# A change to a kernel

A Trainium2 kernel in Tile. Each change is traced through the code before it is run; then its result is given, and at the end why.

## The inputs

From the reference program:

~~~python
D_MODEL = 2048
BATCH = 1
SEQ = 256
DEPTH = 2
CHUNK = 64
Q_BLOCK = 128
N_MIXERS = 2
N_ATTN_LAYERS = (DEPTH + 1) // 2
N_GDN_LAYERS = DEPTH // 2
RMS_EPS = 1e-6
DIFF_HEADS = D_MODEL // 256
DIFF_HEAD_DIM = 128
DIFF_QK_DIM = 2 * DIFF_HEADS * DIFF_HEAD_DIM
DIFF_V_DIM = DIFF_HEADS * 2 * DIFF_HEAD_DIM
LAMBDA_STD = 0.1
GDN_HEAD_DIM = 128
GDN_QK_HEADS = D_MODEL // 128
GDN_V_HEADS = 2 * GDN_QK_HEADS
GDN_REPEAT = GDN_V_HEADS // GDN_QK_HEADS
GDN_KEY_DIM = GDN_QK_HEADS * GDN_HEAD_DIM
GDN_VALUE_DIM = GDN_V_HEADS * GDN_HEAD_DIM
GDN_CONV = 4
GDN_IN_DIM = 2 * GDN_KEY_DIM + 2 * GDN_VALUE_DIM + 2 * GDN_V_HEADS
D_FF = ((8 * D_MODEL // 3 + 127) // 128) * 128
FFN_CONV = 3
kernel_name = 'hybrid_diffattn_gdn_convffn'
_drawn_inputs = setup_inputs
def setup_inputs(seed: int = 0) -> dict:
    key = jax.random.key(seed)
    ks = jax.random.split(key, 24)
    f32 = jnp.float32
    def nrm(k, shape, scale):
        return jax.random.normal(k, shape, dtype=f32) * scale
    def gain(k, shape):
        return 1.0 + 0.02 * jax.random.normal(k, shape, dtype=f32)
    na, nb = N_ATTN_LAYERS, N_GDN_LAYERS
    dt = jnp.exp(jax.random.uniform(ks[16], (nb, GDN_V_HEADS), dtype=f32,
                                    minval=math.log(0.001), maxval=math.log(0.1)))
    return {
        'x': nrm(ks[0], (BATCH, SEQ, D_MODEL), 1.0),
        'mixer_norm': gain(ks[1], (DEPTH, D_MODEL)),
        'ffn_norm': gain(ks[2], (DEPTH, D_MODEL)),
        'diff_w_qkv': nrm(ks[3], (na, D_MODEL, 2 * DIFF_QK_DIM + DIFF_V_DIM), D_MODEL ** -0.5),
        'diff_q_norm': gain(ks[4], (na, DIFF_HEAD_DIM)),
        'diff_k_norm': gain(ks[5], (na, DIFF_HEAD_DIM)),
        'diff_lambda_q1': nrm(ks[6], (na, DIFF_HEAD_DIM), LAMBDA_STD),
        'diff_lambda_k1': nrm(ks[7], (na, DIFF_HEAD_DIM), LAMBDA_STD),
        'diff_lambda_q2': nrm(ks[8], (na, DIFF_HEAD_DIM), LAMBDA_STD),
        'diff_lambda_k2': nrm(ks[9], (na, DIFF_HEAD_DIM), LAMBDA_STD),
        'diff_subln': gain(ks[10], (na, 2 * DIFF_HEAD_DIM)),
        'diff_w_o': nrm(ks[11], (na, DIFF_V_DIM, D_MODEL), DIFF_V_DIM ** -0.5),
        'gdn_w_in': nrm(ks[12], (nb, D_MODEL, GDN_IN_DIM), D_MODEL ** -0.5),
        'gdn_conv_w': nrm(ks[13], (nb, GDN_CONV, 2 * GDN_KEY_DIM + GDN_VALUE_DIM), GDN_CONV ** -0.5),
        'gdn_A_log': jnp.log(jax.random.uniform(ks[14], (nb, GDN_V_HEADS), dtype=f32, minval=1.0, maxval=16.0)),
        'gdn_dt_bias': dt + jnp.log(-jnp.expm1(-dt)),
        'gdn_norm': gain(ks[15], (nb, GDN_HEAD_DIM)),
        'gdn_w_out': nrm(ks[17], (nb, GDN_VALUE_DIM, D_MODEL), GDN_VALUE_DIM ** -0.5),
        'ffn_w_up': nrm(ks[18], (DEPTH, D_MODEL, 2 * D_FF), D_MODEL ** -0.5),
        'ffn_conv_w': nrm(ks[19], (DEPTH, FFN_CONV, 2 * D_FF), FFN_CONV ** -0.5),
        'ffn_conv_b': nrm(ks[20], (DEPTH, 2 * D_FF), 0.02),
        'ffn_w_down': nrm(ks[21], (DEPTH, D_FF, D_MODEL), D_FF ** -0.5),
    }
def setup_inputs(seed=0):
    import zlib
    import numpy as np
    out = dict(_drawn_inputs(seed))
    spreads = {}
    factors = {'ffn_norm': 3.095,
     'diff_q_norm': 3.875,
     'diff_k_norm': 3.379,
     'diff_subln': 3.268,
     'gdn_norm': 6.932,
     'ffn_conv_b': 3.174}
    for name, (base, spread) in spreads.items():
        noise = np.random.default_rng([zlib.crc32(name.encode()), seed]).standard_normal(out[name].shape)
        drawn = base * np.exp(spread * noise) if base else spread * noise
        out[name] = __import__('jax').numpy.asarray(drawn.astype(out[name].dtype))
    for name, factor in factors.items():
        out[name] = (out[name] * factor).astype(out[name].dtype)
    return out
~~~

## The kernel

This version passes the check below. Parts that the changes do not touch are left out, as marked.

~~~python
import math
from collections import deque
from contextlib import ExitStack
import concourse.bass as bass
import concourse.tile as tile
from concourse import mybir
F32 = mybir.dt.float32
F32R = mybir.dt.float32r
AF = mybir.ActivationFunctionType
ALU = mybir.AluOpType
AX = mybir.AxisListType
PSUM = bass.MemoryType.PSUM
DATA = mybir.DependencyInfo(mybir.DependencyClass.Sync, mybir.DependencyReason.DATA)
P = 128
T = 256
D = 2048
KD = D // P
EPS = 1e-6
CK = 4
LNEXP = "natural_log_exp_and_others"
class Trunk:
    def __init__(self, ctx, tc):
        self.tc, self.nc = tc, tc.nc
        nc = self.nc
        self.bg = deque()
        self.cp = ctx.enter_context(tc.tile_pool(name="cp", bufs=1))
        self.wp = ctx.enter_context(tc.tile_pool(name="wp", bufs=2))
        self.sp = ctx.enter_context(tc.tile_pool(name="sp", bufs=2))
        self.dps = ctx.enter_context(tc.tile_pool(name="dps", bufs=2, space=PSUM))
        self.dr = ctx.enter_context(tc.tile_pool(name="dr", bufs=1, space=bass.MemoryType.DRAM))
        self.mps = ctx.enter_context(tc.tile_pool(name="mps", bufs=4, space=PSUM))
        self.ones = self.cp.tile([P, P], F32, tag="ones", name="ones")
        nc.vector.memset(self.ones, 1.0)
        self.eps = self.cp.tile([P, 1], F32, tag="eps", name="eps")
        nc.vector.memset(self.eps, EPS)
        self.x = self.cp.tile([P, KD, T], F32, tag="x", name="x")
        self.hs = self.cp.tile([P, KD * 2 * T], F32R, tag="h", name="h")
        self.h = self.rows(self.hs, KD)
        self.onesr = self.cp.tile([P, P], F32R, tag="onesr", name="onesr")
        nc.vector.tensor_copy(self.onesr, self.ones)
        self.squares = []
        self.ss = None
        nc.scalar.preload_act_table_set(LNEXP)
    def rows(self, t, n):
        return [t[:, k * 2 * T:(k + 1) * 2 * T].rearrange("p (i t) -> p i t", i=2) for k in range(n)]
    def mp(self):
        return self.mps.tile([P, 512], F32, tag="mp", name="mp")
    def spawn(self, gen):
        self.bg.append(gen)
    def tick(self):
        for g in list(self.bg):
            if next(g, self) is self:
                self.bg.remove(g)
    def weights(self, ap):
        nc = self.nc
        nk, n = ap.shape[1:]
        def tile_(tag, dt, bufs):
            t = self.wp.tile([P, CK * T], dt, tag=tag, name=tag, bufs=bufs)
            return t[:, :nk * n].rearrange("p (k n) -> p k n", n=n)
        raw, hi, lo = tile_("raw", F32, 3), tile_("whi", F32R, 4), tile_("wlo", F32R, 4)
        nc.sync.dma_start(raw, ap)
        nc.scalar.copy(hi, raw)
        nc.vector.tensor_tensor(lo, raw, hi.bitcast(F32), ALU.subtract)
        return hi, lo
    def chunks(self, kt, ck, first=0):
        c = [(k, min(ck, kt - k)) for k in range(0, kt, ck)]
        return [(0, first), (first, c[0][1] - first)] + c[1:] if first else c
    def banks(self):
        return self.dps.tile([P, 2, 2 * T], F32, tag="ps", name="ps")
    def dense(self, w, kt, acts, tiles=2, lead=0, wide=True):
        nc = self.nc
        ps = self.banks()
        n = 2 * T if wide else T
        for k0, nk in self.chunks(kt, CK, lead):
            hi, lo = self.weights(w[:, k0:k0 + nk, :])
            steps = [(k, c) for k in range(nk) for c in range(tiles)]
            if k0 + nk == kt:
                steps = [(k, c) for c in range(tiles) for k in range(nk)]
            for k, c in steps:
                a = acts(k0 + k)
                first, last = k0 + k == 0, k0 + k == kt - 1
                s = slice(c * P, (c + 1) * P)
                nc.tensor.matmul(ps[:, c, :n], hi[:, k, s], self.turns(a[:, :n // T, :]), start=first, stop=False)
                nc.tensor.matmul(ps[:, c, :T], lo[:, k, s], self.turns(a[:, :1, :]), start=False, stop=last and wide)
                if not wide:
                    nc.tensor.matmul(ps[:, c, :T], hi[:, k, s], self.turns(a[:, 1:, :]), start=False, stop=last)
            self.tick()
        return ps
    def turns(self, a):
        return a.rearrange("p i (q j) -> p i j q", q=2)
    def halves(self, ps):
        return [ps[:, :, i * T:(i + 1) * T].rearrange("p c (j q) -> p c q j", q=2) for i in range(2)]
    def merge(self, ps, u, pool=None):
        nc = self.nc
        n = u.shape[1]
        main, small = self.halves(ps[:, :n])
        v = "p c (q j) -> p c q j"
        if pool is None:
            r = self.rstd.rearrange("p (q j) -> p q j", q=2).unsqueeze(1).to_broadcast([P, n, 2, P])
            nc.vector.tensor_tensor(u.rearrange(v, q=2), main, r, ALU.mult)
            return
        t = pool.tile([P, 2, T], F32, tag="mt", name="mt", bufs=2)[:, :n]
        nc.scalar.copy(t.rearrange(v, q=2), small)
        nc.vector.tensor_tensor(u.rearrange(v, q=2), main, t.rearrange(v, q=2), ALU.add)
        nc.vector.tensor_tensor(u, u, self.rstd.unsqueeze(1).to_broadcast([P, n, T]), ALU.mult)
    def dense_tok(self, w, kt, acts):
        nc = self.nc
        ps = self.banks()
        for k0, nk in self.chunks(kt, CK // 2):
            hi, lo = self.weights(w[:, k0:k0 + nk, :])
            for k in range(nk):
                a = acts(k0 + k)
                first, last = k0 + k == 0, k0 + k == kt - 1
                for c in range(2):
                    ah, al = (a[:, i, c * P:(c + 1) * P] for i in range(2))
                    wh, wl = self.turns(hi[:, k:k + 1, :]), self.turns(lo[:, k:k + 1, :])
                    nc.tensor.matmul(ps[:, c, :], ah, wh, start=first, stop=False)
                    nc.tensor.matmul(ps[:, c, :], ah, wl, start=False, stop=False)
                    nc.tensor.matmul(ps[:, c, :], al, wh, start=False, stop=last)
            self.tick()
        return ps
    def h_acts(self, k):
        return self.h[k]
    def norm_tile(self, k, gcol):
        nc = self.nc
        xt = self.x[:, k, :]
        hi, lo = self.h[k][:, 0, :], self.h[k][:, 1, :]
        nc.scalar.mul(hi, xt, gcol)
        nc.vector.scalar_tensor_tensor(lo, xt, gcol, hi.bitcast(F32), ALU.mult, ALU.subtract)
        self.squares.append(k)
    def add_squares(self):
        nc = self.nc
        for k in self.squares:
            if self.ss is None:
                self.ss = self.sp.tile([P, T], F32, tag="ss", name="ss", bufs=1)
                nc.scalar.square(self.ss, self.x[:, k, :])
                continue
            sq = self.sp.tile([P, T], F32, tag="sq", name="sq", bufs=2)
            nc.scalar.square(sq, self.x[:, k, :])
            nc.vector.tensor_tensor(self.ss, self.ss, sq, ALU.add)
        self.squares = []
    def norm_stat(self, wait=1):
        nc = self.nc
        r = self.sp.tile([P, T + 2], F32, tag="rstd", name="rstd", bufs=1)
        self.rstd, self.rstdc = r[:, :T], r[:, T:]
        for _ in range(wait):
            yield
        self.add_squares()
        yield
        self.add_squares()
        ss, self.ss = self.ss, None
        ps = self.mp()
        nc.tensor.matmul(ps[:, :T], self.ones, ss, start=True, stop=True)
        for c in range(2):
            nc.tensor.matmul(ps[:, T + c:T + c + 1], ss[:, c * P:(c + 1) * P], self.ones[:, :1], start=True, stop=True)
        m = self.sp.tile([P, T + 2], F32, tag="sq", name="ms", bufs=2)
        nc.vector.tensor_scalar(m, ps[:, :T + 2], 1.0 / D, EPS, ALU.mult, ALU.add)
        nc.scalar.activation(r, m, AF.Ln)
        nc.scalar.activation(r, r, AF.Exp, scale=-0.5)
        nc.vector.tensor_tensor(m, m, r, ALU.mult)
        nc.vector.tensor_tensor(m, m, r, ALU.mult)
        nc.vector.tensor_scalar(m, m, -0.5, 1.5, ALU.mult, ALU.add)
        nc.vector.tensor_tensor(r, r, m, ALU.mult)
    def lnexp(self, inst):
        p = self.nc.scalar.preload_act_table_set(LNEXP)
        self.tc.add_manual_dep(p.ins, inst.ins.name, DATA)
        return self.tc.issue_after(p.ins)
    def conv(self, out, u, taps, bias):
        nc = self.nc
        n = len(taps)
        if bias is None:
            nc.scalar.mul(out, u, taps[n - 1])
        else:
            nc.scalar.activation(out, u, AF.Identity, bias=bias, scale=taps[n - 1])
        for j in range(1, n):
            nc.vector.scalar_tensor_tensor(
                out[:, j:], u[:, :T - j], taps[n - 1 - j], out[:, j:], ALU.mult, ALU.add)
    def rsqrt(self, out, ps, n):
        nc = self.nc
        nc.scalar.activation(out, ps, AF.Ln, bias=self.eps, scale=1.0 / n)
        nc.scalar.activation(out, out, AF.Exp, scale=-0.5)
    def split(self, out, a):
        self.nc.scalar.copy(out[:, 0], a)
        self.nc.vector.tensor_tensor(out[:, 1], a, out[:, 0].bitcast(F32), ALU.subtract)
    def total(self, out, parts):
        n = len(parts)
        for i, p in enumerate(parts):
            for j in range(2):
                last = self.nc.tensor.matmul(out, self.onesr, self.pairs(p[:, j]), start=i + j == 0, stop=i + j == n)
        return last
    def pairs(self, a):
        return a.rearrange("p c t -> p t c") if len(a.shape) == 3 else a.rearrange("p (c t) -> p t c", c=2)
    def apart(self, ps):
        return ps.rearrange("p (t c) -> p c t", c=2)
    def add_x(self, k, n, ps, wide=True):
        x = self.x[:, k:k + n, :].rearrange("p c (q j) -> p c q j", q=2)
        for part in self.halves(ps)[:1 + wide]:
            self.nc.vector.tensor_tensor(x, part, x, ALU.add)
    def add_out(self, blk, ps, done, wide=True):
        self.add_x(2 * blk, 2, ps, wide)
        if done:
            for c in range(2):
                done(2 * blk + c)
            self.add_squares()
    def project(self, w, kt, acts, done, final=False):
        n = KD // 2
        for b in range(n):
            ps = self.dense(w[b], kt, acts)
            if b < n - final:
                self.add_out(b, ps, done)
                continue
            for c in range(2):
                k = 2 * b + c
                self.add_x(k, 1, ps[:, c:c + 1])
                done(k)
    def ffn(self, w_up, w_down, nj, cols_ap, done, final=False):
        nc = self.nc
        self.spawn(self.norm_stat())
        with self.tc.tile_pool(name="fp", bufs=1) as fp:
            cols = fp.tile([P, 8 * nj + 64], F32, tag="fcols", name="fcols")[:, :8 * nj]
# ... lines 221 to 223 left out
            rows = self.rows(fp.tile([P, nj * 2 * T], F32R, tag="ac", name="ac"), nj)
            for j in range(nj):
                ps = self.dense(w_up[j], KD, self.h_acts)
                c = []
                u = fp.tile([P, 2, T], F32, tag="u", name="u", bufs=2)
                self.merge(ps, u, fp)
                for half in range(2):
                    o = fp.tile([P, T], F32, tag=f"cv{half}", name="cv", bufs=2)
                    c4 = [cols[:, t, half, j:j + 1] for t in range(4)]
                    self.conv(o, u[:, half, :], c4[:3], c4[3])
                    c.append(o)
                nc.scalar.activation(c[1], c[1], AF.Silu)
                a = c[0]
                nc.vector.tensor_tensor(a, c[0], c[1], ALU.mult)
                ac = rows[j]
                self.split(ac, a)
                acts.append(ac)
            self.project(w_down, nj, lambda k: acts[k], done, final)
    def attention(self, w_qk, w_v, w_o, nh, dist_ap, ident_ap, qg, kg, lvec, sub, start, done, lambda_init):
        nc, mp = self.nc, self.mp
        with self.tc.tile_pool(name="at", bufs=1) as at:
            self.spawn(self.norm_stat(3))
            qgs = at.tile([P, 1], F32, tag="qgs", name="qgs")
            subs = at.tile([P, 2], F32, tag="subs", name="subs")
            lp = at.tile([P, 2], F32, tag="lp", name="lp")
            nlam = at.tile([P, 1], F32, tag="nlam", name="nlam")
            dist = at.tile([P, 384], F32, tag="dist", name="dist")
            ident = at.tile([P, P], F32, tag="ident", name="ident")
            rng = [slice(0, P), slice(P, 384)]
            def prepare():
                for _ in range(5):
                    yield
                nc.sync.dma_start(dist, dist_ap)
                nc.sync.dma_start(ident, ident_ap)
                nc.vector.tensor_scalar(qgs, qg, P ** -0.5, None, ALU.mult)
                nc.vector.tensor_scalar(subs, sub, 1.0 - lambda_init, None, ALU.mult)
                for i in range(2):
                    nc.vector.tensor_tensor(
                        lp[:, i:i + 1], lvec[:, 2 * i:2 * i + 1], lvec[:, 2 * i + 1:2 * i + 2], ALU.mult)
                yield
                pl = mp()
                nc.tensor.matmul(pl[:, :2], self.ones, lp, start=True, stop=True)
                nc.scalar.activation(lp, pl[:, :2], AF.Exp)
                nc.vector.tensor_scalar(nlam, lp[:, 1:2], lp[:, 0:1], -lambda_init, ALU.subtract, ALU.add)
            self.spawn(prepare())
            def squares(r):
                sq = at.tile([P, 2, T], F32, tag="sq", name="sq", bufs=2)
                nc.scalar.square(sq, r)
                sp = at.tile([P, 2, 2, T], F32R, tag="sqp", name="sqp", bufs=3)
                self.split(sp, sq)
                return sp
            def normed(ps, gain):
                r = at.tile([P, 2, T], F32, tag="qkr", name="qkr", bufs=3)
                self.merge(ps, r, at)
                sq = squares(r)
                qn = at.tile([P, 2, T], F32, tag="qkn", name="qkn", bufs=4)
                def go():
                    yield
                    pn = mp()
                    self.total(pn, [sq])
                    ri = at.tile([P, 2, T], F32, tag="ri", name="ri", bufs=2)
                    self.rsqrt(ri, self.apart(pn), P)
                    nc.vector.scalar_tensor_tensor(qn, r, gain, ri, ALU.mult, ALU.mult)
                return qn, go()
            def weigh(h, qn, kn, go, aT):
                yield from go
                yield
                slope = 2.0 ** (-8.0 * (h + 1) / nh)
                l = at.tile([P, 2, 2], F32, tag="l", name="l", bufs=2)
                pr = []
                for s in range(2):
                    sc = mp()
                    nc.tensor.matmul(sc[:, rng[0]], qn[:, s, :P], kn[:, s, :P], start=True, stop=True)
                    nc.tensor.matmul(sc[:, rng[1]], qn[:, s, P:], kn[:, s, :], start=True, stop=True)
                    t = at.tile([P, 384], F32, tag="sc", name="sc", bufs=4)
                    nc.vector.scalar_tensor_tensor(t, dist, -slope, sc[:, :384], ALU.mult, ALU.add)
                    nm = at.tile([P, 2], F32, tag="nm", name="nm", bufs=4)
                    for c in range(2):
                        nc.vector.tensor_reduce(nm[:, c:c + 1], t[:, rng[c]], AX.X, ALU.max, negate=True)
                        nc.scalar.activation(t[:, rng[c]], t[:, rng[c]], AF.Exp, bias=nm[:, c:c + 1],
                                             accum_out=l[:, s, c:c + 1])
                    pr.append(t)
                nc.vector.reciprocal(l, l)
                nc.vector.tensor_scalar(l[:, 1, :], l[:, 1, :], nlam, None, ALU.mult)
                for c in range(2):
                    a, b = pr[0][:, rng[c]], pr[1][:, rng[c]]
                    nc.vector.tensor_scalar(a, a, l[:, 0, c:c + 1], None, ALU.mult)
                    nc.vector.scalar_tensor_tensor(a, b, l[:, 1, c:c + 1], a, ALU.mult, ALU.add)
                yield
                yield
                pt = mp()
                for i in range(3):
                    nc.tensor.transpose(pt[:, i * P:(i + 1) * P], pr[0][:, i * P:(i + 1) * P], ident)
                nc.vector.tensor_copy(aT, pt[:, :384])
            outs = []
            def values(h, v, aT):
# ... lines 320 to 330 left out
                ri = at.tile([P, 2, T], F32, tag="ri", name="ori", bufs=2)
                self.rsqrt(ri[:, 0, :].rearrange("p (c t) -> p c t", c=2), self.apart(pn[:, :T]), 2 * P)
                for e in range(2):
                    on = at.tile([P, T], F32, tag="on", name="on", bufs=2)
                    nc.vector.scalar_tensor_tensor(
                        on, po[:, e * T:(e + 1) * T], subs[:, e:e + 1], ri[:, 0, :], ALU.mult, ALU.mult)
                    ac = at.tile([P, 2, T], F32R, tag=f"ac{h}_{e}", name="ac")
# ... lines 338 to 340 left out
            for h in range(nh):
# ... lines 342 to 345 left out
                aT = at.tile([P, 384], F32, tag=f"aT{h}", name="aT")
                self.spawn(weigh(h, qn, kn, go, aT))
                aTs.append(aT)
            for h in range(0, nh, 2):
                pv = self.dense_tok(w_v[h // 2], KD, self.h_acts)
                v = at.tile([P, 2, 2 * T], F32, tag="v", name="v", bufs=2)
# ... lines 352 to 356 left out
    def await_(self, items, k):
        while len(items) <= k:
            self.tick()
        return items[k]
    def gdn(self, w_gate, w_in, w_z, w_out, nb, hb, gate_ap, const_ap, conv_col, ng, done):
        nc, tc, mp = self.nc, self.tc, self.mp
# ... lines 363 to 365 left out
        gv = 2 * gh
        with tc.tile_pool(name="gd", bufs=1) as gd:
            self.spawn(self.norm_stat())
            con = gd.tile([P, T], F32, tag="con", name="con")
            nc.sync.dma_start(con, const_ap[:, :T])
            ident, mask = con[:, :P], con[:, P:]
            early = gd.tile([P, 2 * T], F32, tag="qs", name="early", bufs=2)
            nc.sync.dma_start(early[:, :P], const_ap[:, T:])
            gp = gd.tile([P, 2, nv], F32, tag="gp", name="gp")
            nc.sync.dma_start(gp, gate_ap)
            TTs, Tas = [], []
            for i in range(2):
                TTs.append(gd.tile([P, 2 * gv, P], F32, tag=f"TT{i}", name="TT"))
                Tas.append(gd.tile([P, 2 * gv, 64], F32, tag=f"Ta{i}", name="Ta"))
# ... lines 380 to 384 left out
            def lin(ps):
                u = gd.tile([P, 2, T], F32, tag="u", name="u", bufs=1)
                self.merge(ps, u)
                return u
            def convs(u, tiles):
                c = gd.tile([P, 2, T], F32, tag="cv", name="cv", bufs=4)
                for i in range(2):
                    self.conv(c[:, i, :], u[:, i, :], [conv_col(t, tiles[i]) for t in range(4)], None)
                nc.scalar.activation(c, c, AF.Silu)
                return c
            def keys(hq, c, cc, b0, res):
                sq = gd.tile([P, 2, T], F32, tag="qs", name="qs", bufs=2)
                nc.scalar.square(sq, c)
                sp = gd.tile([P, 2, 2, T], F32R, tag="qp", name="qp", bufs=1)
                self.split(sp, sq)
                yield
                yield
                while "rows" not in gates:
                    yield
                gc = gates["col"]
                d = gd.tile([P, 2, 384], F32, tag="d", name="d", bufs=2)
                nc.sync.dma_start(d, gates["rows"][2 * hq:2 * hq + 2, :].unsqueeze(0).to_broadcast([P, 2, 384]))
                dv = d[:, :, :T].rearrange("p v (t c) -> p v t c", t=2)
                m4 = mask.unsqueeze(1).unsqueeze(1).to_broadcast([P, 2, 2, P])
                nc.vector.tensor_tensor(dv, dv, m4, ALU.add)
                pn = mp()
                with self.lnexp(self.total(pn, [sp])):
                    self.rsqrt(sq, self.apart(pn), 1)
                    for v in range(2):
                        for t, s in ((1, d[:, v, :P]), (0, d[:, v, P:])):
                            nc.scalar.activation(s, s, AF.Exp, bias=gc[:, t, 2 * hq + v:2 * hq + v + 1])
                nc.vector.tensor_tensor(c, c, sq, ALU.mult)
                q, k = c[:, 0, :], c[:, 1, :]
                yield
                yield
                prods = []
                for r in (k, q):
                    p = mp()
                    nc.tensor.matmul(p[:, :P], k[:, P:], r[:, P:], start=True, stop=True)
                    nc.tensor.matmul(p[:, P:384], k[:, :P], r, start=True, stop=True)
                    prods.append(p)
                lt = gd.tile([P, 2, 384], F32, tag="lt", name="lt", bufs=hb)
                qkt = gd.tile([P, 2, 384], F32, tag="qkt", name="qkt", bufs=hb)
                for v in range(2):
                    nc.vector.tensor_tensor(lt[:, v], prods[0][:, :384], d[:, v], ALU.mult)
                    nc.vector.scalar_tensor_tensor(
                        qkt[:, v], prods[1][:, :384], P ** -0.5, d[:, v], ALU.mult, ALU.mult)
                for v in range(2):
                    b = b0 + v
                    lv = lt[:, v, :T].rearrange("p (t c) -> p t c", t=2)
                    for r in quad:
                        nc.gpsimd.tensor_copy(
                            cc[r, :, 2 * b:2 * b + 2].rearrange("p c t -> p t c"), lv[r, :, r])
                    res.append((lt[:, v], qkt[:, v]))
            def invert(cc, lqs, inv):
                while len(lqs) < 2 * hb:
                    yield
                x = gd.tile([P, 32, 32], F32, tag="s4", name="X", bufs=3)
                nc.vector.transpose(x.rearrange(flat), cc.rearrange(flat))
                t = gd.tile([P, 32, 32], F32, tag="s4", name="Ti", bufs=3)
                nc.vector.tensor_scalar(t, x, -1.0, None, ALU.mult)
                nc.vector.memset(t.rearrange(flat)[:, ::33], 1.0)
                for j in range(1, 31):
                    m = 31 - j
                    tmp = gd.tile([P, T], F32, tag="tmp", name="tmp", bufs=1)
                    w = tmp[:, :m * j].rearrange("p (i c) -> p i c", c=j)
                    nc.vector.tensor_tensor(
                        w, x[:, j + 1:, j:j + 1].to_broadcast([P, m, j]),
                        t[:, j:j + 1, :j].to_broadcast([P, m, j]), ALU.mult)
                    nc.vector.tensor_tensor(t[:, j + 1:, :j], t[:, j + 1:, :j], w, ALU.subtract)
                    if j % 3 == 0:
                        yield
                ttc = gd.tile([P, 32, 32], F32, tag="s4", name="ttc", bufs=3)
                nc.vector.transpose(ttc.rearrange("p m i -> p i m"), t)
                tcc = gd.tile([P, 32, 32], F32, tag="s4", name="tcc", bufs=3)
                nc.vector.transpose(tcc.rearrange("p m c -> p c m"), t.rearrange("p i c -> p c i"))
                inv += [ttc, tcc]
            def levels(TT, Ta, lts, ttc, tcc, m0):
                nm = 2 * len(lts)
                ms = slice(m0, m0 + nm)
                lview = [lt[:, :T].rearrange("p (t c) -> p t c", t=2) for lt in lts]
                def small(n):
                    return mp()[:, :nm * n].rearrange("p (m c) -> p m c", m=nm)
                for s in (1, 3, 0, 2):
                    nc.gpsimd.tensor_copy(TT[quad[s], :, quad[s]], ttc[quad[s], ms, :])
                for s in range(2):
                    nc.gpsimd.tensor_copy(Ta[quad[s], :, quad[s]], tcc[quad[s], ms, :])
                pp = small(32)
                for m in range(nm):
                    for s in (0, 2):
                        nc.tensor.matmul(pp[quad[s + 1], m, :], lview[m // 2][quad[s], m % 2, quad[s + 1]],
                                         tcc[quad[s], m0 + m, :], start=True, stop=True)
                pc = gd.tile([P, 2 * gv, 32], F32, tag="tmp", name="pc", bufs=1)
                nc.vector.tensor_copy(pc[quad[1]], pp[quad[1]])
                nc.scalar.copy(pc[quad[3]], pp[quad[3]])
                yield
                px, py = small(32), small(32)
                for m in range(nm):
                    for s in (2, 0):
                        nc.tensor.matmul(px[quad[s], m, :], pc[quad[s + 1], m, :], ttc[quad[s + 1], m0 + m, :],
                                         start=True, stop=True)
                    nc.tensor.matmul(py[quad[1], m, :], TT[quad[1], m, quad[1]], pc[quad[1], m, :],
                                     start=True, stop=True)
                nc.vector.tensor_scalar(Ta[quad[1], :, quad[0]], py[quad[1]], -1.0, None, ALU.mult)
                for s in (0, 2):
                    nc.scalar.mul(TT[quad[s], :, quad[s + 1]], px[quad[s]], -1.0)
                yield
                pq = small(64)
                for m in range(nm):
                    nc.tensor.matmul(pq[64:, m, :], lview[m // 2][:64, m % 2, 64:], Ta[:64, m, :], start=True, stop=True)
                nc.vector.tensor_copy(Ta[64:], pq[64:])
                yield
                pz = small(64)
                for m in range(nm):
                    nc.tensor.matmul(pz[:64, m, :], Ta[64:, m, :], TT[64:, m, 64:], start=True, stop=True)
                nc.vector.tensor_scalar(TT[:64, :, 64:], pz[:64], -1.0, None, ALU.mult)
            def to_tokens(c, vt, g, ready):
                yield
                yield
                p = mp()
                for t in range(2):
                    for i in range(2):
                        nc.tensor.transpose(p[:, (2 * t + i) * P:(2 * t + i + 1) * P], c[:, i, t * P:(t + 1) * P], ident)
                nc.scalar.copy(vt[:, :, g:g + 2, :], p.rearrange("p (t v c) -> p t v c", t=2, v=2))
                ready.append(g)
            def group(gi, gr, lqs, inv, vt, ready, zts, acts):
                TT, Ta = TTs[gi % 2], Tas[gi % 2]
                n = 2 * len(gr)
                while len(inv) < 2:
                    yield
                yield
                sub = lqs[2 * gr[0]:2 * gr[-1] + 2]
                yield from levels(TT, Ta, [lt for lt, _ in sub], *inv, 4 * gr[0])
                while len(ready) < len(gr):
                    yield
                yield
                def prod(terms):
                    p = mp().rearrange("p (v c) -> p v c", c=P)
                    for v in range(n):
                        for i, (l, r) in enumerate(terms):
                            nc.tensor.matmul(p[:, v, :], l(v), r[:, v, :], start=i == 0, stop=i == len(terms) - 1)
                    return p[:, :n, :]
                w0 = gd.tile([P, gv, P], F32, tag="w0", name="w0", bufs=1)
                w1, r1 = vt[:, 0], vt[:, 1]
                nc.scalar.copy(w0[:, :n, :], prod([(lambda v: TT[:, 2 * v + 1, :], vt[:, 0])]))
                yield
                yield
# ... lines 532 to 536 left out
                s = gd.tile([P, 2, gv], F32, tag="os", name="os", bufs=2)
                os = []
                for t in range(2):
# ... lines 540 to 545 left out
                    sq = gd.tile([P, gv, P], F32, tag="qs", name="osq", bufs=2)
# ... lines 547 to 563 left out
                for v0 in range(0, n, 2):
# ... lines 565 to 569 left out
                    oc = gd.tile([P, 2, 2, T], F32R, tag="oc", name="oc", bufs=hb)
# ... lines 571 to 575 left out
            def out(b, acts):
                for blk in range(KD // 2):
                    ps = self.dense(w_out[b * (KD // 2) + blk], 2 * hb, lambda k: self.await_(acts, k), wide=False)
                    self.add_out(blk, ps, done if b == nb - 1 else None, False)
            pg = self.dense(w_gate, KD, self.h_acts, tiles=1, wide=False)
            self.spawn(self.gates(gd, pg, nv, gp, ident, early, gates))
            pend = None
            for b in range(nb):
                heads = range(b * hb, (b + 1) * hb)
                cc = gd.tile([P, 32, 32], F32, tag="s4", name="Cc", bufs=3)
# ... lines 586 to 589 left out
                for op, i in plan + [("v", i) for i in range(1, hb)]:
# ... lines 591 to 596 left out
                    elif op == "z":
                        gr = groups[i]
                        zt = zts[i] = gd.tile([P, 2, gv, P], F32, tag="vz", name="zt", bufs=4)
# ... lines 600 to 603 left out
                    else:
                        gi = i // gh
                        gr = groups[gi]
                        if i == gr[0]:
                            vt = gd.tile([P, 2, gv, P], F32, tag="vz", name="vt", bufs=4)
# ... lines 609 to 618 left out
    def gates(self, gd, pg, nv, gp, ident, early, res):
        nc, mp = self.nc, self.mp
        triu, rows = early[:, :P], early[:nv, P:]
        t0 = gd.tile([P, 4, 2, 64], F32, tag="vz", name="gt0", bufs=4)
        t1 = gd.tile([P, 4, 2, 64], F32, tag="vz", name="gt1", bufs=4)
        y, e, s, r, q = [t[:, :, :2 * nv] for t in (t0[:, 0], t0[:, 1], t0[:, 2], t0[:, 3], t1[:, 0])]
        w = t1[:, 1:3].rearrange("p a t c -> p a (t c)")
        lin = gd.tile([P, T], F32, tag="tmp", name="glin", bufs=1)
# ... lines 627 to 631 left out
        for t in range(2):
            nc.vector.tensor_scalar(y[:, t, :nv], pt[:, t, :nv], -1.0, None, ALU.mult)
            nc.vector.tensor_tensor(y[:, t, nv:], pt[:, t, nv:], gp[:, 1, :], ALU.add)
        nc.vector.scalar_tensor_tensor(e, y, -1.0, y, ALU.mult, ALU.min)
        nc.scalar.activation(e, e, AF.Exp)
        nc.vector.tensor_scalar(r, e, 2.0, None, ALU.add)
        nc.vector.reciprocal(r, r)
        nc.vector.tensor_tensor(s, e, r, ALU.mult)
        nc.vector.tensor_tensor(r, s, s, ALU.mult)
        nc.vector.tensor_scalar(q, r, 1.0 / 15, None, ALU.mult)
        for k in range(13, 1, -2):
            nc.vector.scalar_tensor_tensor(q, q, 1.0 / k, r, ALU.add, ALU.mult)
        nc.vector.scalar_tensor_tensor(q, q, 1.0, s, ALU.add, ALU.mult)
        nc.vector.tensor_scalar(y, y, 0.0, None, ALU.max)
        nc.vector.scalar_tensor_tensor(q, q, 2.0, y, ALU.mult, ALU.add)
        a = gd.tile([P, nv], F32, tag="ga", name="ga")
        nc.scalar.activation(a, gp[:, 0, :], AF.Exp)
        nc.gpsimd.memset(w, 0.0)
        for t in range(2):
            nc.vector.scalar_tensor_tensor(w[:, t, :nv], q[:, t, nv:], -1.0, a, ALU.mult, ALU.mult)
        yield
        yield
        yield
        pc = mp()[:, :2 * nv].rearrange("p (t h) -> p t h", t=2)
        nc.tensor.matmul(pc[:, 0, :], triu, w[:, 0, :nv], start=True, stop=True)
        nc.tensor.matmul(pc[:, 1, :], triu, w[:, 1, :nv], start=True, stop=False)
        nc.tensor.matmul(pc[:, 1, :], self.ones, w[:, 0, :nv], start=False, stop=True)
        col = gd.tile([P, 2, nv], F32, tag="gc", name="gc")
        nc.vector.scalar_tensor_tensor(col, pc, -1.0, q[:, :, :nv], ALU.mult, ALU.subtract)
        pr = mp()[:, :T]
        nc.tensor.matmul(pr[:, :P], w[:, 0, :], triu, start=True, stop=True)
        nc.tensor.matmul(pr[:, P:], w[:, 0, :], self.ones, start=True, stop=False)
# ... lines 664 to 666 left out
        res["rows"] = self.dr.tile([nv, 384], F32, tag="grow", name="grow")
        nc.sync.dma_start(res["rows"], rows)
        res["col"] = col
NH = 8
NJ = 43
NQ = 16
NB, HB = 4, 4
NV = 2 * NQ
def _tiles(a):
    return a.reshape(-1, P).T
# ... lines 677 to 688 left out
    def blocks(w, kt, starts):
        w = w.reshape(kt, P, -1)
        return np.stack([np.concatenate([w[:, :, a:a + n] for a, n in s], 2) for s in starts]).transpose(0, 2, 1, 3)
    def pairs(n):
        return [[(T * i, T)] for i in range(n)]
# ... lines 694 to 699 left out
    go = x["gdn_w_out"][0].reshape(NB, 2 * HB, P, D // T, T).transpose(0, 3, 2, 1, 4)
    up = [[(j * P, P), (ff + j * P, P)] for j in range(NJ)]
    q, k = np.arange(P)[:, None], np.arange(T)[None]
    dist = []
# ... lines 704 to 714 left out
    def turned(w):
        return w.reshape(*w.shape[:-1], T, 2).swapaxes(-1, -2).reshape(w.shape)
# ... lines 717 to 737 left out
def trunk_kernel(tc, a, out):
    nc = tc.nc
    with ExitStack() as ctx:
        t = Trunk(ctx, tc)
        n = a["cols"].shape[1]
        cols = t.cp.tile([P, n], F32, tag="cols", name="cols")
        nc.sync.dma_start(cols[:, :KD], a["cols"][:, :KD])
        parts = t.chunks(KD, CK, 1)
        def load():
            if parts:
                k, n = parts.pop(0)
                nc.scalar.dma_start(t.x[:, k:k + n, :], a["x"][:, k:k + n, :])
        load()
        pos = [0]
        def take(n):
            pos[0] += n
            return cols[:, pos[0] - n:pos[0]]
        def one(c, i):
            return c[:, i:i + 1]
        mixer, ffn = take(2 * KD), take(2 * KD)
        qg, kg, lvec, sub, ng = take(1), take(1), take(4), take(2), take(1)
        gconv = take(4 * 4 * NQ)
        def then(gain, layer):
            return lambda k: t.norm_tile(k, one(gain, layer * KD + k))
        starts = [k for k, _ in parts]
        begun = []
        def start(k):
            if len(begun) <= k:
                if k == 0 or k in starts:
                    load()
                if k == KD - 1:
                    nc.scalar.dma_start(cols[:, KD:], a["cols"][:, KD:])
                then(mixer, 0)(k)
                t.add_squares()
                begun.append(k)
            return t.h[k]
        t.attention(a["w_qk"], a["w_v"], a["w_o"], NH, a["dist"], a["const"][:, :P], qg, kg, lvec, sub, start, then(ffn, 0),
                    0.8 - 0.6 * math.exp(-0.3 * 0))
        t.ffn(a["w_up0"], a["w_down0"], NJ, a["fcols0"], then(mixer, 1))
        t.gdn(a["w_gate"], a["w_in"], a["w_z"], a["w_out"], NB, HB, a["gate"], a["const"],
              lambda tap, tile_: one(gconv, tap * 4 * NQ + tile_), ng, then(ffn, 1))
        t.ffn(a["w_up1"], a["w_down1"], NJ, a["fcols1"],
              lambda k: nc.sync.dma_start(out[:, k, :], t.x[:, k, :]), final=True)
def kernel(**inputs):
    import concourse.bacc as bacc
    from concourse.bass_utils import run_bass_kernel_spmd
    arrays = _layout(inputs)
    nc = bacc.Bacc("TRN2", target_bir_lowering=False, num_devices=1)
    aps = {k: nc.dram_tensor(k, v.shape, mybir.dt.from_np(v.dtype), kind="ExternalInput").ap()
           for k, v in arrays.items()}
    out = nc.dram_tensor("out", (P, KD, T), F32, kind="ExternalOutput").ap()
    with tile.TileContext(nc, schedule_with_timeline_sim=True) as tc:
        trunk_kernel(tc, aps, out)
    r = run_bass_kernel_spmd(nc, [arrays], core_ids=[0]).results[0]["out"]
    return r.transpose(1, 0, 2).reshape(1, D, T).transpose(0, 2, 1)
~~~

## The check

Each version is built for the chip and then run in the instruction-level simulator with its race detector on. The run must end, and the outputs must be finite and agree with the reference within bounds. A version can fail by a data race, a semaphore race, a deadlock, NaN or inf, wrong values, a read of memory that it has not written, or a refusal by the build. The simulator fills memory that was never written with NaN and refuses most reads of bytes that still belong to an earlier tile. Tile gives a tile its slot at its first write; tiles of one tag take their slots in the order in which the code first writes them, while other ready work may be reordered; a deadlock over slots is found when the kernel is built.

## Change 1, to the kernel above

~~~diff
--- before.py
+++ after.py
@@ -17,6 +17,7 @@
 KD = D // P
 EPS = 1e-6
 CK = 4
+WARM = 18
 LNEXP = "natural_log_exp_and_others"
 class Trunk:
     def __init__(self, ctx, tc):
@@ -40,6 +41,7 @@
         nc.vector.tensor_copy(self.onesr, self.ones)
         self.squares = []
         self.ss = None
+        self.stat = False
         nc.scalar.preload_act_table_set(LNEXP)
     def rows(self, t, n):
         return [t[:, k * 2 * T:(k + 1) * 2 * T].rearrange("p (i t) -> p i t", i=2) for k in range(n)]
@@ -58,8 +60,8 @@
             t = self.wp.tile([P, CK * T], dt, tag=tag, name=tag, bufs=bufs)
             return t[:, :nk * n].rearrange("p (k n) -> p k n", n=n)
         raw, hi, lo = tile_("raw", F32, 3), tile_("whi", F32R, 4), tile_("wlo", F32R, 4)
-        nc.sync.dma_start(raw, ap)
-        nc.scalar.copy(hi, raw)
+        self.loaded = nc.sync.dma_start(raw, ap)
+        self.cast = nc.scalar.copy(hi, raw)
         nc.vector.tensor_tensor(lo, raw, hi.bitcast(F32), ALU.subtract)
         return hi, lo
     def chunks(self, kt, ck, first=0):
@@ -90,7 +92,7 @@
         return a.rearrange("p i (q j) -> p i j q", q=2)
     def halves(self, ps):
         return [ps[:, :, i * T:(i + 1) * T].rearrange("p c (j q) -> p c q j", q=2) for i in range(2)]
-    def merge(self, ps, u, pool=None):
+    def merge(self, ps, u, pool=None, scaled=True):
         nc = self.nc
         n = u.shape[1]
         main, small = self.halves(ps[:, :n])
@@ -102,7 +104,10 @@
         t = pool.tile([P, 2, T], F32, tag="mt", name="mt", bufs=2)[:, :n]
         nc.scalar.copy(t.rearrange(v, q=2), small)
         nc.vector.tensor_tensor(u.rearrange(v, q=2), main, t.rearrange(v, q=2), ALU.add)
-        nc.vector.tensor_tensor(u, u, self.rstd.unsqueeze(1).to_broadcast([P, n, T]), ALU.mult)
+        if scaled:
+            self.scale(u)
+    def scale(self, u):
+        self.nc.vector.tensor_tensor(u, u, self.rstd.unsqueeze(1).to_broadcast([P, u.shape[1], T]), ALU.mult)
     def dense_tok(self, w, kt, acts):
         nc = self.nc
         ps = self.banks()
@@ -139,12 +144,28 @@
             nc.scalar.square(sq, self.x[:, k, :])
             nc.vector.tensor_tensor(self.ss, self.ss, sq, ALU.add)
         self.squares = []
-    def norm_stat(self, wait=1):
+    def first_squares(self, pool):
+        nc = self.nc
+        s2 = pool.tile([P, 2, T], F32, tag="s2", name="s2")
+        for k in range(0, KD, 2):
+            q2 = s2 if k == 0 else pool.tile([P, 2, T], F32, tag="q2", name="q2", bufs=2)
+            with self.tc.issue_after(self.cast.ins):
+                nc.scalar.square(q2, self.x[:, k:k + 2, :])
+            if k:
+                nc.vector.tensor_tensor(s2, s2, q2, ALU.add)
+            if k % 4:
+                yield
+        self.ss = self.sp.tile([P, T], F32, tag="ss", name="ss", bufs=1)
+        nc.vector.tensor_tensor(self.ss, s2[:, 0, :], s2[:, 1, :], ALU.add)
+        self.squares = []
+    def norm_stat(self, wait=1, pool=None):
         nc = self.nc
         r = self.sp.tile([P, T + 2], F32, tag="rstd", name="rstd", bufs=1)
         self.rstd, self.rstdc = r[:, :T], r[:, T:]
         for _ in range(wait):
             yield
+        if pool is not None:
+            yield from self.first_squares(pool)
         self.add_squares()
         yield
         self.add_squares()
@@ -152,15 +173,18 @@
         ps = self.mp()
         nc.tensor.matmul(ps[:, :T], self.ones, ss, start=True, stop=True)
         for c in range(2):
-            nc.tensor.matmul(ps[:, T + c:T + c + 1], ss[:, c * P:(c + 1) * P], self.ones[:, :1], start=True, stop=True)
+            last = nc.tensor.matmul(
+                ps[:, T + c:T + c + 1], ss[:, c * P:(c + 1) * P], self.ones[:, :1], start=True, stop=True)
         m = self.sp.tile([P, T + 2], F32, tag="sq", name="ms", bufs=2)
         nc.vector.tensor_scalar(m, ps[:, :T + 2], 1.0 / D, EPS, ALU.mult, ALU.add)
-        nc.scalar.activation(r, m, AF.Ln)
-        nc.scalar.activation(r, r, AF.Exp, scale=-0.5)
+        with self.lnexp(last):
+            self.root = nc.scalar.activation(r, m, AF.Ln)
+            nc.scalar.activation(r, r, AF.Exp, scale=-0.5)
         nc.vector.tensor_tensor(m, m, r, ALU.mult)
         nc.vector.tensor_tensor(m, m, r, ALU.mult)
         nc.vector.tensor_scalar(m, m, -0.5, 1.5, ALU.mult, ALU.add)
         nc.vector.tensor_tensor(r, r, m, ALU.mult)
+        self.stat = True
     def lnexp(self, inst):
         p = self.nc.scalar.preload_act_table_set(LNEXP)
         self.tc.add_manual_dep(p.ins, inst.ins.name, DATA)
@@ -242,7 +266,7 @@
     def attention(self, w_qk, w_v, w_o, nh, dist_ap, ident_ap, qg, kg, lvec, sub, start, done, lambda_init):
         nc, mp = self.nc, self.mp
         with self.tc.tile_pool(name="at", bufs=1) as at:
-            self.spawn(self.norm_stat(3))
+            self.spawn(self.norm_stat(4, at))
             qgs = at.tile([P, 1], F32, tag="qgs", name="qgs")
             subs = at.tile([P, 2], F32, tag="subs", name="subs")
             lp = at.tile([P, 2], F32, tag="lp", name="lp")
@@ -253,8 +277,9 @@
             def prepare():
                 for _ in range(5):
                     yield
-                nc.sync.dma_start(dist, dist_ap)
-                nc.sync.dma_start(ident, ident_ap)
+                with self.tc.issue_after(self.loaded.ins):
+                    nc.sync.dma_start(dist, dist_ap)
+                    nc.sync.dma_start(ident, ident_ap)
                 nc.vector.tensor_scalar(qgs, qg, P ** -0.5, None, ALU.mult)
                 nc.vector.tensor_scalar(subs, sub, 1.0 - lambda_init, None, ALU.mult)
                 for i in range(2):
@@ -274,17 +299,23 @@
                 return sp
             def normed(ps, gain):
                 r = at.tile([P, 2, T], F32, tag="qkr", name="qkr", bufs=3)
-                self.merge(ps, r, at)
-                sq = squares(r)
+                self.merge(ps, r, at, False)
                 qn = at.tile([P, 2, T], F32, tag="qkn", name="qkn", bufs=4)
-                def go():
+                def finish():
+                    self.scale(r)
+                    return squares(r)
+                sq = finish() if self.stat else None
+                def go(sq):
+                    while not self.stat:
+                        yield
+                    sq = sq or finish()
                     yield
                     pn = mp()
                     self.total(pn, [sq])
                     ri = at.tile([P, 2, T], F32, tag="ri", name="ri", bufs=2)
                     self.rsqrt(ri, self.apart(pn), P)
                     nc.vector.scalar_tensor_tensor(qn, r, gain, ri, ALU.mult, ALU.mult)
-                return qn, go()
+                return qn, go(sq)
             def weigh(h, qn, kn, go, aT):
                 yield from go
                 yield
@@ -397,13 +428,20 @@
                 nc.scalar.square(sq, c)
                 sp = gd.tile([P, 2, 2, T], F32R, tag="qp", name="qp", bufs=1)
                 self.split(sp, sq)
+                def fetch():
+                    d = gd.tile([P, 2, 384], F32, tag="d", name="d", bufs=2)
+                    nc.sync.dma_start(d, gates["rows"][2 * hq:2 * hq + 2, :].unsqueeze(0).to_broadcast([P, 2, 384]))
+                    return d
+                d = fetch() if "rows" in gates else None
                 yield
                 yield
                 while "rows" not in gates:
                     yield
+                if d is None:
+                    d = fetch()
+                    yield
+                    yield
                 gc = gates["col"]
-                d = gd.tile([P, 2, 384], F32, tag="d", name="d", bufs=2)
-                nc.sync.dma_start(d, gates["rows"][2 * hq:2 * hq + 2, :].unsqueeze(0).to_broadcast([P, 2, 384]))
                 dv = d[:, :, :T].rearrange("p v (t c) -> p v t c", t=2)
                 m4 = mask.unsqueeze(1).unsqueeze(1).to_broadcast([P, 2, 2, P])
                 nc.vector.tensor_tensor(dv, dv, m4, ALU.add)
@@ -452,7 +490,7 @@
                         w, x[:, j + 1:, j:j + 1].to_broadcast([P, m, j]),
                         t[:, j:j + 1, :j].to_broadcast([P, m, j]), ALU.mult)
                     nc.vector.tensor_tensor(t[:, j + 1:, :j], t[:, j + 1:, :j], w, ALU.subtract)
-                    if j % 3 == 0:
+                    if True:
                         yield
                 ttc = gd.tile([P, 32, 32], F32, tag="s4", name="ttc", bufs=3)
                 nc.vector.transpose(ttc.rearrange("p m i -> p i m"), t)
@@ -512,6 +550,7 @@
                 n = 2 * len(gr)
                 while len(inv) < 2:
                     yield
+                yield
                 yield
                 sub = lqs[2 * gr[0]:2 * gr[-1] + 2]
                 yield from levels(TT, Ta, [lt for lt, _ in sub], *inv, 4 * gr[0])
@@ -645,7 +684,8 @@
         nc.vector.tensor_scalar(y, y, 0.0, None, ALU.max)
         nc.vector.scalar_tensor_tensor(q, q, 2.0, y, ALU.mult, ALU.add)
         a = gd.tile([P, nv], F32, tag="ga", name="ga")
-        nc.scalar.activation(a, gp[:, 0, :], AF.Exp)
+        with self.tc.issue_after(self.root.ins):
+            nc.scalar.activation(a, gp[:, 0, :], AF.Exp)
         nc.gpsimd.memset(w, 0.0)
         for t in range(2):
             nc.vector.scalar_tensor_tensor(w[:, t, :nv], q[:, t, nv:], -1.0, a, ALU.mult, ALU.mult)
@@ -746,9 +786,12 @@
         def load():
             if parts:
                 k, n = parts.pop(0)
-                nc.scalar.dma_start(t.x[:, k:k + n, :], a["x"][:, k:k + n, :])
+                nc.sync.dma_start(t.x[:, k:k + n, :], a["x"][:, k:k + n, :])
         load()
         pos = [0]
+        warm = t.mp()
+        for _ in range(WARM):
+            nc.tensor.matmul(warm[:, :P], t.onesr, t.onesr, start=True, stop=True)
         def take(n):
             pos[0] += n
             return cols[:, pos[0] - n:pos[0]]
@@ -766,9 +809,9 @@
                 if k == 0 or k in starts:
                     load()
                 if k == KD - 1:
-                    nc.scalar.dma_start(cols[:, KD:], a["cols"][:, KD:])
+                    with tc.issue_after(t.loaded.ins):
+                        nc.sync.dma_start(cols[:, KD:], a["cols"][:, KD:])
                 then(mixer, 0)(k)
-                t.add_squares()
                 begun.append(k)
             return t.h[k]
         t.attention(a["w_qk"], a["w_v"], a["w_o"], NH, a["dist"], a["const"][:, :P], qg, kg, lvec, sub, start, then(ffn, 0),
~~~

### Trace

1. The diff, in order:
 - `WARM`: 18 matmuls into one `mp` bank.
 - `self.stat`: a new flag. `self.loaded` and `self.cast`: handles on the raw DMA and the hi cast.
 - `merge`/`scale`: the multiply by `rstd` may be split off.
 - `first_squares`: tags `s2` (1 buffer) and `q2` (2) in `at`, reading `x` two tiles at a time.
 - `norm_stat`: takes a pool, orders Ln/Exp with `lnexp`, sets `self.root` and `stat`.
 - `attention`: wait of 4; ordered `dist`/`ident` DMAs; `normed` finishes later.
 - `keys`: `d` (2 buffers) may be fetched earlier, or two ticks before its use.
 - `invert`: a yield on every j; `group`: one yield more.
 - `gates`: the Exp follows `root`.
 - Loads of `x` and `cols` move to the sync queue; `t.add_squares()` leaves `start`.

2. Warm-up. Does `onesr` hold data? `nc.vector.tensor_copy(self.onesr, self.ones)` writes it in `__init__`. Each product is [128,128], 512 bytes per partition of one bank, with `start=True`. Nobody reads `warm`, and its slot is released after the last product. All writes come from TensorE with one full tile position, so no bank conflict arises. Closed.

3. `x` before the squares. `parts` is (0,1),(1,3),(4,4),(8,4),(12,4); `load()` runs once at first, then at k=0,1,4,8, so every tile is loaded in code by k=8. `norm_stat(4, at)` waits through ticks 1 to 4 and reads `x` at tick 5, when the first dense has passed all 16 tiles whether it has four or five chunks. Squares at k=0,2 then yield; 6, 10 and 14 yield at ticks 6, 7, 8; tick 9 writes `ss`; tick 10 sets `rstd` and `stat`. The middle pair k=8 is added into `s2` without a yield. `self.squares = []` prevents a second count of the 16 entries that `norm_tile` appended. The sum is complete.

4. Unscaled q and k. Can `r` be used before `rstd`? `while not self.stat: yield` holds `go`, and `norm_stat` is spawned ahead of it, so at tick 10 it sets `stat` first in `tick`. `finish()` then traces `scale(r)` before `squares(r)`. Three `qkr` slots cover q0, k0 and the next q; the fourth first write comes several ticks after q0 is consumed. No cycle there.

5. Space in `at`, in bytes per partition. cp: 512+32+16384+32768+512+1344 = 51552, with 329 columns. wp: 12288+16384+16384 = 45056. sp: 1024+2112+1056 = 4192. at: mt 4096, qkr 6144, qkn 8192, sq 4096, sqp 12288, ri 4096, sc 6144, aT 12288, v 8192, on 2048, ac 32768, dist 1536, ident 512, small tiles about 320, s2 2048, q2 4096 = 108864. The sum is 209664 against about 208 KiB, the usable figure the Trainium skill gives for SBUF. It fits by about 3,200 on the printed tags; `values` is partly left out and could add a tag.

6. Ordering helpers. `self.cast` and the squares are both on ScalarE; `self.loaded` and the moved DMAs are both on sync; `weights` runs before any `acts` call, so the handles exist. `self.root` is set by earlier norms before `gates`. `last` is the product that reads `ss`; `preload` waits on it and nothing behind it feeds it. The `cols[:, KD:]` DMA is traced at k=15, and `prepare` reads `qg` at tick 6. Closed.

7. `keys`. Could a later head overtake and reorder `res`? The fast path appends four ticks after its start. The slow path appends four ticks after its fetch, and that fetch is no later than the first tick on which another head can start fast; the bg order settles ties. `rows` and `col` are set without a yield between them. Order holds; two `d` slots suffice, since a lifetime is about four ticks.

8. `invert` and tag `s4`, three slots. In one block the code writes Cc, X, Ti, ttc, tcc. With the next Cc last: ttc takes Cc's slot (free after X), tcc takes X's (free after the loop), and the next Cc takes Ti's (free after tcc). What if the next Cc is first written before ttc? Then the new Cc takes the old Cc's slot and ttc takes X's. The tcc write needs a third slot, but Ti is read by that very transpose, the new Cc is held until its own X, which comes behind tcc in the tag's order, and ttc is held by `levels`, which needs tcc through `pc`. That is a cycle.

9. Does the order change? Count ticks after the last q/k dense of block 0. The head's generator starts on tick 1, and at best appends on tick 5. `invert` sees eight entries at tick 5 or 6 and then yields 30 times, so ttc and tcc come at tick 35 or 36. The old `j % 3` gave ten yields, tick 15 or 16. What remains in the block is at most two z (`dense_tok`, 8 ticks each, as `small(64)` with 512 columns gives groups of two heads) and four v denses of 4 ticks: 32. `pend = None` leaves block 0 no earlier output projection to add ticks. So the next block begins at tick 32 or before, ahead of ttc.

10. When is the next Cc first written? The copies in `keys` fill only m = 0..15 of 32 (b runs to 7), yet `nc.vector.transpose(x.rearrange(flat), cc.rearrange(flat))` reads all 1024 columns. Some write must therefore fill the rest before that transpose; the lines just behind `cc = gd.tile(...)` are left out, and so are those that form `plan` and end the block. A fill beside the tile's creation falls before ttc. A fill after the first dense would fall near tick 36 and might escape.

11. `group` gets one yield; its waits on `inv` and `ready` remain, and it only moves later. No separate fault.

12. Weighing. Squares, deferred scaling, queues and `d` close on their lines. The lengthened inversion puts the next block's Cc ahead of ttc and tcc in a three-slot tag, which has no legal release. The forecast is a slot deadlock at build; the doubt lies in the left-out fill and plan.

Verdict before the run: it deadlocks (chance of passing: 36 in 100).

### Result

The version deadlocked.

~~~text
DeadlockException: Deadlock detected!
Tile d_12904 (needed by I-12905, InstDMACopy from kernel.py::433) is waiting for a slot of tag 'd' (without tag= or offset=, a tile's tag is its name) of pool 'gd' (bufs=2); all of that tag's slots are held by d_12406, d_12690.
Tile tcc_12268 (needed by I-12269, InstStreamTranspose from kernel.py::498) is waiting for a slot of tag 's4' of pool 'gd' (bufs=3); all of that tag's slots are held by Cc_12167, Ti_11386, ttc_12266.
Tile qp_12687 (needed by I-12688, InstTensorCopy from kernel.py::207) is waiting for a slot of tag 'qp' (without tag= or offset=, a tile's tag is its name) of pool 'gd' (bufs=1); all of that tag's slots are held by qp_12403.
Tile cv_13261 (needed by I-13262, InstActivation from kernel.py::196) is waiting for a slot of tag 'cv' (without tag= or offset=, a tile's tag is its name) of pool 'gd' (bufs=4); all of that tag's slots are held by cv_12308, cv_12610, cv_12808, cv_13056.
Tile ps_13646 (needed by I-13653, InstMatmult from kernel.py::85) is waiting for a slot of tag 'ps' (without tag= or offset=, a tile's tag is its name) of pool 'dps' (bufs=2); all of that tag's slots are held by ps_13272, ps_13475.
Tile whi_13794 (needed by I-13797, InstTensorCopy from kernel.py::64) is waiting for a slot of tag 'whi' (without tag= or offset=, a tile's tag is its name) of pool 'wp' (bufs=4); all of that tag's slots are held by whi_13648, whi_13681, whi_13714, whi_13747.
Tile raw_13898 (needed by I-13901, InstDMACopy from kernel.py::63) is waiting for a slot of tag 'raw' (without tag= or offset=, a tile's tag is its name) of pool 'wp' (bufs=3); all of that tag's slots are held by raw_13793, raw_13826, raw_13859.
If the tiles on a line above must be live at the same time, raise bufs= for their tag or give some of them another tag.
  line 832, in kernel: with tile.TileContext(nc, schedule_with_timeline_sim=True) as tc:
~~~

## Trying a fix

Steps 8 and 9 found it: `tcc_12268` waits while `Cc_12167`, `Ti_11386` and `ttc_12266` hold all three `s4` slots. The `if True:` yields set it off. Restoring `j % 3` traces both transposes before the next `Cc`, without spending SBUF on a fourth slot.

~~~diff
--- before.py
+++ after.py
@@ -491,5 +491,5 @@
                         t[:, j:j + 1, :j].to_broadcast([P, m, j]), ALU.mult)
                     nc.vector.tensor_tensor(t[:, j + 1:, :j], t[:, j + 1:, :j], w, ALU.subtract)
-                    if True:
+                    if j % 3 == 0:
                         yield
                 ttc = gd.tile([P, 32, 32], F32, tag="s4", name="ttc", bufs=3)
~~~

Ten yields bring `ttc` and `tcc` back to about tick 16, ahead of the next `Cc` near tick 32, so the old release order of `s4` returns. The group's extra yield shifts `levels` by one tick, inside that margin. The remaining risk is a fault hidden by the build's stop: the early `d` fetch, the attention tags, or a race in the deferred scaling. Those lines traced cleanly, so a pass is likely. Chance of passing: 84 in 100.

The patched version passed the check.

The run confirms the forecast: with ten yields the version builds and passes the check, though the patched version was not run on a chip. It cures the slot cycle by trace order and adds no dependency; `s4` still has three slots. It gives up the finer spread of `invert`. "near tick 32" is the trace's upper bound, and rests on the left-out `plan`. No run tested each of the other hunks alone.

## Why change 1 failed

The rule is given with the check: tiles of one tag are first written in code order, so a new `Cc` that gets in first cannot step aside for a later `tcc`. Before the change the ten yields protected these lines, by the order of the trace alone. The other waits in the message are likely consequences: `pp` comes from `mp()`, so later `mp` tiles stand behind its first write.

On a chip. The build stops while the instructions are being ordered, so no program exists and nothing reaches a chip.

The trace in hindsight. The forecast was right, and steps 8 and 9 decided it: the cycle in the three `s4` slots and the tick count. The run of the patched version bears out the cycle and the order of the new `Cc` ahead of `ttc`, since it changes only the yields of `invert`; it does not show the exact ticks.

Step 9's "at most two z" rests on left-out lines: 512 columns only cap a group at two heads, and `gh` and `plan` are not printed. Step 10's doubt about when `Cc` is filled is settled, since the new `Cc` already holds a slot in the message. Step 7's "two `d` slots suffice" is not refuted: the `d` wait is likely downstream, and the patched version passes with two.

To carry over. When yields are added to a background generator that writes tiles of a shared tag, count its ticks against the loop that first writes the next round's tile of that tag. If that tile gets in first, check that some holder can release its slot without waiting for the generator's last tile.
